# A change to a kernel

A Trainium2 kernel in Tile for eight cores. Each change is traced through the code before it is run; then its result is given, and at the end why.

## The inputs

From the reference program:

~~~python
D_MODEL = 2048
BATCH = 1
SEQ = 512
DEPTH = 2
MIX_WIDTH = D_MODEL
EPS = 1e-6
BLOCK = 128
NEG = -1e30
SWA_WIDTH = MIX_WIDTH // 2
SWA_HEAD_DIM = 64
SWA_Q_HEADS = SWA_WIDTH // SWA_HEAD_DIM
SWA_KV_HEADS = 2
SWA_GROUP = SWA_Q_HEADS // SWA_KV_HEADS
WINDOW = 128
MLA_WIDTH = MIX_WIDTH - SWA_WIDTH
MLA_V_DIM = 128
MLA_HEADS = MLA_WIDTH // MLA_V_DIM
MLA_NOPE_DIM = 128
MLA_ROPE_DIM = 64
MLA_QK_DIM = MLA_NOPE_DIM + MLA_ROPE_DIM
Q_LORA_RANK = 384
KV_LORA_RANK = 256
ROPE_THETA = 10000.0
A_Q = SWA_Q_HEADS * SWA_HEAD_DIM
A_KV = SWA_KV_HEADS * SWA_HEAD_DIM
A_GATE = SWA_WIDTH
B_GATE = MLA_WIDTH
IN_WIDTH = A_Q + 2 * A_KV + A_GATE + Q_LORA_RANK + KV_LORA_RANK + MLA_ROPE_DIM + B_GATE
DEPTH_2 = 1
N_META = 16
SB_HEADS = 8
SB_HEAD_DIM = D_MODEL // 16
SB_WIDTH = SB_HEADS * SB_HEAD_DIM
POOL_WINDOWS = (2, 4, 8, 16)
POOL_GROUPS = len(POOL_WINDOWS)
POOL_WIDTH = D_MODEL // 2
POOL_GROUP_DIM = POOL_WIDTH // POOL_GROUPS
Q_BLOCK = 128
RMS_EPS = 1e-6
def setup_float32(seed=0):
    out = dict(first_inputs(seed))
    for name, value in second_inputs(seed + 1).items():
        if name != "x":
            out[name + "_2"] = value
    return out
def setup_float32(seed=0):
    import zlib
    import numpy as np
    out = dict(_drawn_inputs(seed))
    spreads = {}
    factors = {'attn_norm_g': 6.916,
     'swa_sinks': 3.745,
     'q_a_norm_g': 8.0,
     'kv_a_norm_g': 8.0,
     'meta_tokens_2': 4.388,
     'norm_gain_2': 5.622,
     'final_gain_2': 2.845}
    for name, (base, spread) in spreads.items():
        noise = np.random.default_rng([zlib.crc32(name.encode()), seed]).standard_normal(out[name].shape)
        drawn = base * np.exp(spread * noise) if base else spread * noise
        out[name] = __import__('jax').numpy.asarray(drawn.astype(out[name].dtype))
    for name, factor in factors.items():
        out[name] = (out[name] * factor).astype(out[name].dtype)
    return out
def setup_inputs():
    return {k: jnp.asarray(v).astype(jnp.bfloat16) for k, v in setup_float32(0).items()}
~~~

## The kernel

This version passes the check below. Parts that the changes do not touch are left out, as marked.

~~~python
import numpy as np
import concourse.bass as bass
from concourse import mybir
BF = mybir.dt.bfloat16
F16 = mybir.dt.float16
F32 = mybir.dt.float32
I16 = mybir.dt.int16
AF = mybir.ActivationFunctionType
OP = mybir.AluOpType
AX = mybir.AxisListType
DBG = None
GROUPS = [list(range(8))]
S = 512
NEG = -1e30
XS = 2.0 ** -6
YS = 2.0 ** -6
def input_shard_spec():
    return {}
def _tables():
    p = np.arange(128)
    core = np.zeros((8, 128, 16), np.float32)
    selk = np.zeros((8, 128, 192), np.float16)
# ... lines 23 to 59 left out
    return dict(core=core, selk=selk, rope=rope, swa=swa, dup=dup, im=im)
def kernel(tc, ins, outs):
    nc = tc.nc
    out = outs[0]
    T = {k: nc.inline_tensor(v, name="tbl_" + k) for k, v in _tables().items()}
    pid = nc.sync.partition_id()
    V, A, PE, G, SY = nc.vector, nc.scalar, nc.tensor, nc.gpsimd, nc.sync
    ds = bass.ds
    grow = (pid * 128) & 768
    def dump(name, ap):
        if DBG is None:
            return
        t = nc.dram_tensor("dbg_" + name, list(ap.shape), ap.dtype)
        nc.sync.dma_start(out=t[:], in_=ap)
        DBG.append("dbg_" + name)
    from contextlib import ExitStack
    es = ExitStack()
    with es:
        cp = es.enter_context(tc.tile_pool(name="const", bufs=1))
        wp = es.enter_context(tc.tile_pool(name="wts", bufs=1))
        bp = es.enter_context(tc.tile_pool(name="big", bufs=3))
        kp = es.enter_context(tc.tile_pool(name="keep", bufs=1))
        wk = es.enter_context(tc.tile_pool(name="work", bufs=2))
        wk8 = es.enter_context(tc.tile_pool(name="work8", bufs=7))
        wk4 = es.enter_context(tc.tile_pool(name="work4", bufs=10))
        sm = es.enter_context(tc.tile_pool(name="small", bufs=4))
        pacc = es.enter_context(tc.tile_pool(name="pacc", bufs=3, space=bass.MemoryType.PSUM))
        psc = es.enter_context(tc.tile_pool(name="psc", bufs=2, space=bass.MemoryType.PSUM))
        ppt = es.enter_context(tc.tile_pool(name="ppt", bufs=2, space=bass.MemoryType.PSUM))
        py = es.enter_context(tc.tile_pool(name="py", bufs=1, space=bass.MemoryType.PSUM))
        def acc_tile():
            return pacc.tile([128, 512], F32, name="acc")
        def sc_tile():
            return psc.tile([128, 512], F32, name="sc")
        def big_tile(shape, dt):
            n = 1
            for d in shape[1:]:
                n *= d
            return bp.tile(shape, dt, name="big")
        x = ins["x"][0]
        pg = nc.gpsimd.partition_id()
        im = cp.tile([128, 256], F32, name="im")
        rows0 = cp.tile([16, 128], BF, name="rows0")
        A.dma_start(out=rows0[:], in_=ins["attn_norm_g"][0].rearrange("(s p) -> s p", p=128))
        A.dma_start(out=im[:, 0:128], in_=T["im"][:, 0:128])
        rowsq = cp.tile([10, 128], BF, name="rowsq")
        A.dma_start(out=rowsq[0:6, :], in_=ins["q_a_norm_g"].rearrange("l (s p) -> (l s) p", p=128))
        A.dma_start(out=rowsq[6:10, :], in_=ins["kv_a_norm_g"].rearrange("l (s p) -> (l s) p", p=128))
        xn = big_tile([128, 4, 2048], BF)
        xr = x.rearrange("(t p) c -> p t c", p=128)
        def load_x(c):
            SY.dma_start(out=xn[:, :, 512 * c:512 * (c + 1)], in_=xr[:, :, 512 * c:512 * (c + 1)])
        def after(inst, pre):
            if pre is not None:
                tc.add_manual_dep(inst.ins, pre.ins.name,
                                  mybir.DependencyInfo(mybir.DependencyClass.Sync, mybir.DependencyReason.DATA),
                                  reason="hold prefetch")
        def wtile(name, src, ncol, nk=16, pre=None):
            t = wp.tile([128, nk, ncol], BF, name=name)
            after(SY.dma_start(out=t[:], in_=src.rearrange("(k p) c -> p k c", p=128)), pre)
            return t
        w_in = ins["w_in"]
        W = {}
        def load_sh(l, pre=None):
            off = ((pid * 128 + 1280) & 2047) + 1024
            W["sh", l] = wtile("w_sh%d" % l, w_in[l][:, ds(off, 128)], 128, pre=pre)
        def load_qa(l, pre=None):
            W["qa", l] = wtile("w_qa%d" % l, w_in[l][:, ds(pid * 128, 128)], 128, pre=pre)
        def load_b(l, pre=None):
            wq = wp.tile([128, 3, 256], BF, name="w_qb%d" % l)
            src = ins["w_q_b"][l].rearrange("(k p) c -> p k c", p=128)
            after(SY.dma_start(out=wq[:, :, 0:192], in_=src[:, :, ds(pid * 192, 192)]), pre)
            W["qb", l] = wq
            W["kvb", l] = wtile("w_kvb%d" % l, ins["w_kv_b"][l][:, ds(pid * 256, 256)], 256, 2, pre=pre)
        def load_ga(l, pre=None):
            W["ga", l] = wtile("w_ga%d" % l, w_in[l][:, ds(pid * 128 + 1280, 128)], 128, pre=pre)
        def load_gb(l, pre=None):
            W["gb", l] = wtile("w_gb%d" % l, w_in[l][:, ds(pid * 128 + 3008, 128)], 128, pre=pre)
        def load_out(l, pre=None):
            W["out", l] = wtile("w_out%d" % l, ins["w_out"][l][:, ds(pid * 256, 256)], 256, pre=pre)
# ... lines 140 to 143 left out
        core = cp.tile([128, 16], F32, name="core")
# ... lines 145 to 147 left out
        selk = cp.tile([128, 192], F16, name="selk")
        SY.dma_start(out=selk[:], in_=T["selk"][ds(pid, 1), :, :].rearrange("o p c -> (o p) c"))
        dup = cp.tile([128, 256], F16, name="dup")
        SY.dma_start(out=dup[:], in_=T["dup"][:])
        rows = cp.tile([32, 128], BF, name="rows")
        vrow = cp.tile([1, 520], BF, name="vrow")
        tmpc = kp.tile([128, 2, 512], F32, name="xnew0")
        swat = tmpc[:, 0, :].rearrange("p (a k) -> p a k", a=2)
        rope = cp.tile([128, 3, S], F32, name="rope")
        xo = kp.tile([128, 4, 256], BF, name="xo")
        V.memset(rows[:], 0.0)
        def rows_load(lo, src):
            G.dma_start(out=rows[lo:lo + src.shape[0], :], in_=src)
# ... lines 161 to 165 left out
        def loads_consts(pre):
            after(SY.dma_start(out=tmpc[:, 1, 0:256], in_=T["im"][:, 128:384]), pre)
            after(SY.dma_start(out=swat, in_=T["swa"][:]), pre)
            after(SY.dma_start(out=im[:, 128:256], in_=T["im"][:, 384:512]), pre)
        def loads_mid0(pre):
            after(SY.dma_start(out=xo[:], in_=xr[:, :, ds(pid * 256, 256)]), pre)
            load_out(0, pre)
            load_sh(1, pre)
            load_qa(1, pre)
            load_b(1, pre)
            load_ga(1, pre)
            load_gb(1, pre)
            load_out(1, pre)
            load_u(pre)
        w2 = ins["w_in_2"][0]
        B = {}
        def wtile2(name, off, ncol, pre=None):
            return wtile(name, w2[:, ds(off, ncol)], ncol, pre=pre)
        def load_u(pre):
            B["u"] = wtile2("w_u2", grow + 4096, 256, pre)
            w_pw = wp.tile([128, 2, 128], BF, name="w_pw")
            after(SY.dma_start(out=w_pw[:], in_=ins["pool_w_2"][0].rearrange("g r d -> (g r) d")
                               [ds(grow, 256), ds((pid & 1) * 128, 128)].rearrange("(k p) d -> p k d", p=128)), pre)
            B["pw"] = w_pw
        def loads_mid1(pre):
            B["k"] = wtile2("w_qa0", pid * 128 + 1024, 128, pre)
            B["v"] = wtile2("w_ga0", pid * 128 + 2048, 128, pre)
            B["q"] = wtile2("w_sh0", pid * 128, 128, pre)
            B["ga"] = wtile2("w_gb0", pid * 128 + 3072, 128, pre)
            B["gp"] = wtile2("w_sh1", pid * 128 + 5120, 128, pre)
            B["mp"] = wtile2("w_mp2", pid * 256 + 8192, 256, pre)
        def loads_late(pre):
            B["ma"] = wtile2("w_out0", pid * 256 + 6144, 256, pre)
            B["pu"] = wtile("w_ga1", ins["w_pool_up_2"][0][:, ds(pid * 256, 256)], 256, 8, pre)
            B["au"] = wtile("w_qa1", ins["w_attn_up_2"][0][:, ds(pid * 256, 256)], 256, 8, pre)
            B["o"] = wtile("w_out1", ins["w_out_2"][0][:, ds(pid * 256, 256)], 256, pre=pre)
        ident = im[:, 0:128]
        identb = cp.tile([128, 128], BF, name="identb")
        V.tensor_copy(identb[:], im[:, 0:128])
        identh = cp.tile([128, 128], F16, name="identh")
        V.tensor_copy(identh[:], im[:, 0:128])
        onesf = cp.tile([128, 128], F32, name="onesf")
        V.memset(onesf[:], 1.0)
        zerof = cp.tile([128, 1], F32, name="zerof")
        V.memset(zerof[:], 0.0)
        warm = cp.tile([128, 512], BF, name="warm")
        V.memset(warm[:], 0.0)
        onesb = cp.tile([1, 128], BF, name="onesb")
        V.memset(onesb[:], 1.0)
        mhalf = cp.tile([128, 8], F32, name="mhalf")
        G.memset(mhalf[:], -0.5)
        pw_ = psc.tile([128, 512], F32, name="sc")
        for i in range(14):
            PE.matmul(pw_[:], warm[:, 0:128], warm[:], start=True, stop=True)
        cols = cp.tile([128, 16], F32, name="cols")
        colsq = cp.tile([128, 10], F32, name="colsq")
        cols2 = cp.tile([128, 32], F32, name="cols2")
        pt = psc.tile([128, 16], BF, name="sc")
        PE.transpose(pt[:], rows0[:], identb[0:16, 0:16])
        V.tensor_copy(cols[:], pt[:])
        def order(inst, pre):
            tc.add_manual_dep(inst.ins, pre.ins.name,
                              mybir.DependencyInfo(mybir.DependencyClass.NoSync, mybir.DependencyReason.DATA),
                              reason="queue order")
        def row_loads(pre):
            i_ = G.dma_start(out=vrow[:, 512:516].rearrange("o (l a) -> o l a", l=2), in_=ins["swa_sinks"][:, ds(pg * 2, 2)].unsqueeze(0))
            order(i_, pre)
            rows_load(16, g1r[ds(pg * 2, 2), :])
            rows_load(18, gfr[ds(pg * 2, 2), :])
            rows_load(20, g2r[ds(pg * 2, 2), :])
            rows_load(22, ins["pool_scale_2"][0].rearrange("(s p) -> s p", p=128)[ds(pg, 1), :])
            rows_load(0, g2r)
            G.dma_start(out=vrow[:, 0:256], in_=ins["final_norm_g"][ds(pg * 256, 256)].unsqueeze(0))
            hold["rl"] = G.dma_start(out=vrow[:, 256:512], in_=ins["final_gain_2"][ds(pg * 256, 256)].unsqueeze(0))
        gq = {l: cp.tile([128, 1], F32, name="gq%d" % l) for l in range(2)}
        vb = cp.tile([128, 520], F32, name="vb")
        gown1 = cp.tile([128, 2], F32, name="gown1")
        gown2 = cp.tile([128, 2], F32, name="gown2")
        swab = cp.tile([128, 2, 256], F32, name="swab")
        g2col = cp.tile([128, 2, 2], BF, name="g2col")
        maskb = cp.tile([128, 256], BF, name="maskb")
        def gq_consts():
            pt = psc.tile([128, 10], BF, name="sc")
            PE.transpose(pt[:], rowsq[:], identb[0:10, 0:10])
            first = V.tensor_copy(colsq[:], pt[:])
            for l in range(2):
                t = sm.tile([128, 6], F32, name="gtmp")
                V.tensor_mul(t[:, 0:3], colsq[:, 3 * l:3 * l + 3], core[:, 2:5])
                V.tensor_mul(t[:, 3:5], colsq[:, 6 + 2 * l:8 + 2 * l], core[:, 5:7])
                V.tensor_copy(t[:, 5:6], core[:, 7:8])
                last = V.reduce_sum(gq[l][:], t[:], axis=AX.X)
            return [first, last]
        def late_consts():
            pt = ppt.tile([128, 32], BF, name="pt")
            PE.transpose(pt[:], rows[:], identb[0:32, 0:32])
            V.tensor_copy(cols2[:], pt[:])
            for a, b in ((512, 516), (0, 512)):
                pv = sc_tile()
                PE.matmul(pv[:, 0:b - a], onesb[:], vrow[:, a:b], start=True, stop=True)
                A.copy(vb[:, a:b], pv[:, 0:b - a])
        def late_consts1():
            V.tensor_scalar(gown1[:], cols2[:, 16:18], XS, None, op0=OP.mult)
            for m in range(2):
                V.tensor_copy(g2col[:, m, 0:1], onesf[:, 0:1])
                V.tensor_mul(g2col[:, m, 1:2], cols2[:, 18 + m:19 + m], cols2[:, 18 + m:19 + m])
            V.scalar_tensor_tensor(gown2[:], in0=cols2[:, 18:20], scalar=XS, in1=cols2[:, 20:22], op0=OP.mult, op1=OP.mult)
        def late_consts2(cv):
            for a in range(2):
                cv(V.scalar_tensor_tensor(swab[:, a, :], in0=swat[:, 0, :], scalar=core[:, a:a + 1], in1=swat[:, 1, :],
                                          op0=OP.mult, op1=OP.add))
            cv(V.tensor_copy(maskb[:], tmpc[:, 1, 0:256]))
        def rsqrt4(dst, src, scale, eps):
            t = sm.tile([128, 4], F32, name="rs_t")
            V.tensor_scalar(t[:], src, scale, eps, op0=OP.mult, op1=OP.add)
            G.tensor_tensor(dst, t[:], mhalf[:, 0:4], op=OP.pow)
        def bcast4(name, rs4, mul=1.0, pre_mm=None, cpe=None):
            dg = wk8.tile([128, 4, 128], F32, name="w2")
# ... lines 283 to 291 left out
            bc = kp.tile([128, 512], F32, name=name)
            A.copy(bc[:], pb[:])
            return bc
        def tok_sums(dst, sqs, pre=None, rhs=None):
            rhs = rhs or [onesf[:, 0:1]] * len(sqs)
            w = rhs[0].shape[1]
            ps_ = psc.tile([128, 4 * w], F32, name="sc")
# ... lines 299 to 307 left out
        def warm_mm(ps_, n, pre=None):
            for i in range(n):
                mm = PE.matmul(ps_[:], identb[:], warm[:], start=True, stop=True)
                if i == 0 and pre is not None:
                    order(mm, pre)
        wsc = [wp.tile([128, 16, 256], F16, name=n) for n in ("w_out1", "w_u2", "w_mp2")]
# ... lines 314 to 317 left out
            def __call__(self, inst):
                if self.last is not None:
                    order(inst, self.last)
                self.last = inst
                return inst
        def chain(insts):
            for a_, b_ in zip(insts, insts[1:]):
                order(b_, a_)
        def scale_hi(name, c, eng):
            k = slice(4 * c, 4 * c + 4)
            t = wk8.tile([128, 4, 128], F32, name="w2")
            i_ = eng.tensor_tensor(t[:], W[name, 0][:, k, :], cols[:, k].unsqueeze(2).to_broadcast([128, 4, 128]), op=OP.mult)
            return t, i_, A.copy(H0[name][:, k, :], t[:])
        def scale_lo(name, c, t, eng):
            k = slice(4 * c, 4 * c + 4)
            return eng.tensor_tensor(L0[name][:, k, :], t[:], H0[name][:, k, :], op=OP.subtract)
        xT = big_tile([128, 16, 512], BF)
        seqv, seqp, seqa = [], [], []
        def xpose(c):
            for s in range(4 * c, 4 * c + 4):
                tp = (ppt, psc)[s % 2].tile([128, 512], BF, name=("pt", "sc")[s % 2])
                for t in range(4):
                    mm = PE.transpose(tp[:, t * 128:(t + 1) * 128], xn[:, t, s * 128:(s + 1) * 128], identb[:])
                    seqp.append(mm)
                seqv.append(V.tensor_copy(xT[:, s, :], tp[:]))
        ss0 = kp.tile([128, 4, 4], F32, name="ss0")
        rse0 = kp.tile([128, 4], F32, name="rse0")
        def x_square(c, t):
            junk = wk4.tile([128, 512], BF, name="w1")
            return A.activation(junk[:], xn[:, t, 512 * c:512 * (c + 1)], AF.Square, accum_out=ss0[:, t, c:c + 1])
        hold = {}
        sh0 = acc_tile()
        def sh_part(c, tab, first=False, last=False):
            for k in range(4 * c, 4 * c + 4):
                seqp.append(PE.matmul(sh0[:], tab["sh"][:, k, :], xT[:, k, :], start=(first and k == 4 * c), stop=(last and k == 4 * c + 3)))
        ts = {}
        def hi_(name, c, eng):
            ts[name, c], i_, a_ = scale_hi(name, c, eng)
            seqa.append(a_)
            if eng is V:
                seqv.append(i_)
            return i_
        def lo_(name, c, eng):
            i_ = scale_lo(name, c, ts[name, c], eng)
            if eng is V:
                seqv.append(i_)
# ... lines 364 to 390 left out
            i_ = G.tensor_tensor(H0["ga"][:, k, :], W["ga", 0][:, k, :], cols[:, k].unsqueeze(2).to_broadcast([128, 4, 128]), op=OP.mult)
# ... lines 392 to 396 left out
        def x_stats(pre_mm, cpe):
            for i, (c, t) in enumerate(sq_next):
                if i < 3:
                    order(x_square(c, t), hold["sq"])
                else:
                    junk = wk4.tile([128, 512], BF, name="w1")
                    xs = xn[:, t, 512 * c:512 * (c + 1)]
                    order(V.tensor_tensor_reduce(junk[:], xs, xs, 1.0, 0.0, OP.mult, OP.add, ss0[:, t, c:c + 1]), seqv[-1])
            ssum0 = sm.tile([128, 4], F32, name="ssum0")
            V.reduce_sum(ssum0[:], ss0[:], axis=AX.X)
            rsqrt4(rse0[:], ssum0[:], 1.0 / 2048, 1e-6)
            return bcast4("bc", rse0, pre_mm=pre_mm, cpe=cpe)
        def own_x():
            xres = kp.tile([128, 2, 512], F32, name="xres0")
            for m in range(2):
                tp = psc.tile([128, 512], BF, name="sc")
                for t in range(4):
                    PE.transpose(tp[:, t * 128:(t + 1) * 128], xo[:, t, m * 128:(m + 1) * 128], identb[:])
                A.copy(xres[:, m, :], tp[:])
            return xres
        def mm_unit(acc, pairs, first=True, last=True):
            n = len(pairs)
            for i, (w, r) in enumerate(pairs):
                mm = PE.matmul(acc, w, r, start=(first and i == 0), stop=(last and i == n - 1))
            return mm
        def split_unit(acc, pairs, n0, mid):
            mm = mm_unit(acc, pairs[:n0], True, False)
            r = mid(mm)
            mm_unit(acc, pairs[n0:], False, True)
            return r
        def gate_in(acc, bc):
            h = wk8.tile([128, 512], F32, name="w2")
            V.tensor_mul(h[:], acc[:], bc[:])
            return h
        def gate_out(h, name, on_pool=False):
            t = wk8.tile([128, 512], F32, name="w2")
            A.activation(t[:], h[:], AF.Tanh, scale=0.5)
            g = kp.tile([128, 512], F32, name=name)
            if on_pool:
                G.tensor_tensor(t[:], t[:], h[:], op=OP.mult)
                G.tensor_tensor(g[:], t[:], h[:], op=OP.add)
            else:
                V.scalar_tensor_tensor(g[:], in0=t[:], scalar=1.0, in1=h[:], op0=OP.add, op1=OP.mult)
            return g
        def gate(acc, bc, name):
            return gate_out(gate_in(acc, bc), name)
        def transpose_p(P_, nblk, src_w=128):
            pt = ppt.tile([128, nblk, 128], F16, name="pt")
            for i in range(nblk):
                PE.transpose(pt[:, i, :], P_[i], identh[:])
            o = wk4.tile([128, 4, 128], F16, name="w1")
            V.tensor_copy(o[:, 0:nblk, :], pt[:])
            return o
        def layer(l, units, rse, make_bc, dual, xres, gown, last):
# ... lines 451 to 453 left out
            if l == 0:
                acc = sh0
            else:
                acc, acq = acc_tile(), acc_tile()
                mm_unit(acc[:, 0:256], units("sh", 0))
                mm_unit(acq[:, 0:256], units("qa", 0))
                mm_unit(acc[:, 256:512], units("sh", 1))
            nh = 1024 if dual else 512
            mine = kp.tile([128, nh], F16, name="mine_c")
            A.activation(mine[:, 0:512], acc[:], AF.Copy, scale=gq[l][:])
            if dual:
                seqv.append(V.scalar_tensor_tensor(mine[:, 512:1024], in0=acc[:], scalar=gq[l][:], in1=mine[:, 0:512],
                                                   op0=OP.mult, op1=OP.subtract))
                for c in range(1, 4):
                    lo_("qa", c, V)
                chain(seqv[-5:])
            sq = wk8.tile([128, 512], F32, name="w2")
            hold["sq"] = A.activation(sq[:], acc[:], AF.Square)
            msum = kp.tile([128, 4], F32, name="msum")
            if l == 0:
                acc = acc_tile()
                lastmm = split_unit(acc[:], units("qa"), 16, lambda mm: tok_sums(msum[:], [sq[:]], mm))
            else:
                acc = acq
                lastmm = split_unit(acc[:, 256:512], units("qa", 1), 14, lambda mm: tok_sums(msum[:], [sq[:]], mm))
            np_ = nh // 512
            ec = big_tile([128, np_, 8, 512], F16)
            esum = kp.tile([128, 8, 4], F32, name="esum")
# ... lines 482 to 491 left out
            if l == 0:
                late_consts()
            cv, cpe = Chain(), Chain()
            qdt = F32 if dual else F16
            parts = [0, 1] if dual else [0]
            def slot(s, part):
                return ec[:, part, s, :]
            def mmc(acc, pairs):
                n = len(pairs)
                for i, (w, r) in enumerate(pairs):
                    cpe(PE.matmul(acc, w, r, start=(i == 0), stop=(i == n - 1)))
            qa = kp.tile([128, 512], qdt, name="qa")
            rb = []
            def rope_bc(pre=None):
                for j in range(2):
                    r = wk8.tile([128, 512], F32, name="w2")
                    i_ = G.tensor_tensor(r[:], rope[:, 1 + j, :], bc[:], op=OP.mult)
                    if pre is not None:
                        order(i_, pre)
                    rb.append(r)
                return i_
            def qa_evict():
                return V.scalar_tensor_tensor(qa[:], in0=acc[:], scalar=0.125, in1=bc[:], op0=OP.mult, op1=OP.mult)
            def gate_late(name_):
                ag = acc_tile()
                for h in range(2):
                    mm_unit(ag[:, 256 * h:256 * h + 256], units(name_, h))
                g = kp.tile([128, 512], F32, name="g" + name_)
                A.copy(g[:], ag[:])
                return g
            def gate_end(g, pre=None):
                i_ = G.tensor_tensor(g[:], g[:], bc[:], op=OP.mult)
                if pre is not None:
                    order(i_, pre)
                t = wk8.tile([128, 512], F32, name="w2")
                A.activation(t[:], g[:], AF.Tanh, scale=0.5)
                G.tensor_tensor(t[:], t[:], g[:], op=OP.mult)
                G.tensor_tensor(g[:], t[:], g[:], op=OP.add)
            if l == 1:
                bc = make_bc()
                qa_evict()
                rope_bc()
                ga = gate_late("ga")
            qn = kp.tile([128, 512], qdt, name="qn")
            def q_nope():
                aq = acc_tile()
                mmc(aq[:], [(wq[:, k, 0:128], slot(k, a)) for a in parts for k in range(3)])
                A.copy(qn[:], aq[:])
            if l == 0:
                bc = make_bc(q_nope, cpe)
            else:
                q_nope()
            cv(hold["dg"])
            rw = kp.tile([128, 2, 4], F32, name="rw")
            for j, w_ in enumerate((384, 256)):
                cv(V.scalar_tensor_tensor(rw[:, j, :], in0=rse[:], scalar=1.0 / w_, in1=rse[:], op0=OP.mult, op1=OP.mult))
            lat = kp.tile([128, 2, 4], F32, name="lat")
            cv(V.tensor_tensor(lat[:], esum[:, 0:4:3, :], esum[:, 1:5:3, :], op=OP.add))
            cv(V.tensor_tensor(lat[:, 0, :], lat[:, 0, :], esum[:, 2, :], op=OP.add))
            cv(V.tensor_tensor(lat[:], lat[:], rw[:], op=OP.mult))
            cv(V.tensor_scalar(lat[:], lat[:], 1e-6, None, op0=OP.add))
            for j in (1, 0):
                lat_end = G.tensor_tensor(lat[:, j, :], lat[:, j, :], mhalf[:, 0:4], op=OP.pow)
            if l == 0:
                late_consts2(cv)
            rkv = lat[:, 1, :]
            cv(V.tensor_tensor(rkv, rkv, rse[:], op=OP.mult))
            dgk = kp.tile([128, 4, 128], F32, name="xres0")
            cv(V.tensor_tensor(dgk[:], ident.unsqueeze(1).to_broadcast([128, 4, 128]), rkv.unsqueeze(2).to_broadcast([128, 4, 128]), op=OP.mult))
            aq = acc_tile()
            mmc(aq[:], [(wq[:, k, 128:256], slot(k, a)) for a in parts for k in range(3)])
            qr = kp.tile([128, 512], qdt, name="qr")
            cv(V.tensor_mul(qr[:], aq[:], rope[:, 0, :]))
            if l == 0:
                cv(qa_evict())
            if l == 0:
                i_ = rope_bc(lat_end)
                for c in range(4):
                    k = slice(4 * c, 4 * c + 4)
                    order(G.tensor_tensor(H0["gb"][:, k, :], W["gb", 0][:, k, :], cols[:, k].unsqueeze(2).to_broadcast([128, 4, 128]), op=OP.mult), i_)
            ak = acc_tile()
            mmc(ak[:], [(selk[:, 0:128], slot(6, a)) for a in parts])
            ka = kp.tile([128, 512], qdt, name="ka")
            cv(V.tensor_mul(ka[:], ak[:], bc[:]))
            pv = ppt.tile([128, 4, 64], F32, name="pt")
            for t in range(4):
                mmc(pv[:, t, :], [(slot(7, 0)[:, t * 128:(t + 1) * 128], selk[:, 128:192])])
            (loads_mid0, loads_mid1)[l](cpe.last)
            va = kp.tile([128, 4, 64], F16, name="va")
            pb = ppt.tile([128, 512], F32, name="pt")
            mmc(pb[:], [(onesf[:], dgk[:].rearrange("p t j -> p (t j)"))])
            bkv = kp.tile([128, 512], F32, name="bkv")
            A.copy(bkv[:], pb[:])
            qs = kp.tile([128, 4], F32, name="qs")
            cv(V.scalar_tensor_tensor(qs[:], in0=lat[:, 0, :], scalar=192.0 ** -0.5, in1=rse[:], op0=OP.mult, op1=OP.mult))
            nqs = kp.tile([128, 4], F32, name="nqs")
            cv(V.scalar_tensor_tensor(nqs[:], in0=lat[:, 0, :], scalar=-(192.0 ** -0.5), in1=rse[:], op0=OP.mult, op1=OP.mult))
            for t in range(4):
                A.activation(va[:, t, :], pv[:, t, :], AF.Copy, scale=rse[:, t:t + 1])
            if l == 0:
                late_consts1()
            ysw = kp.tile([128, 512], F16, name="ysw")
            sink = vb[:, 512 + 2 * l:514 + 2 * l]
            swa_p = []
            def swa_scores(n):
                k0 = 0 if n else 128
                sc = wk8.tile([128, 2, 257], F32, name="w2")
                cv(V.tensor_copy(sc[:, :, 256:257], sink.unsqueeze(2)))
                mx = sm.tile([128, 2], F32, name="mx")
                for a in range(2):
                    pscr = psc.tile([128, 256], F32, name="sc")
                    mmc(pscr[:, k0:256], [(qa[64 * a:64 * a + 64, n * 128:(n + 1) * 128],
                                           ka[64 * a:64 * a + 64, n * 128 - 128 + k0:(n + 1) * 128])])
                    cv(V.tensor_tensor_reduce(sc[:, a, k0:256], pscr[:, k0:256], swab[:, a, k0:256], 1.0, sink[:, a:a + 1],
                                              OP.add, OP.max, mx[:, a:a + 1]))
                nm = sm.tile([128, 2], F32, name="nm")
                cv(V.tensor_scalar(nm[:], mx[:], -1.0, None, op0=OP.mult))
                P_ = wk4.tile([128, 2, 264], F16, name="w1")
                su = sm.tile([128, 2], F32, name="su")
                for a in range(2):
                    A.activation(P_[:, a, k0:257], sc[:, a, k0:257], AF.Exp, bias=nm[:, a:a + 1], accum_out=su[:, a:a + 1])
                swa_p.append((n, k0, P_, su))
            k1 = acc_tile()
            mmc(k1[:], [(dup[0:64, 0:128], slot(5, a)[0:64, :]) for a in parts])
            k1c = wk8.tile([128, 512], F32, name="w2")
            cv(V.tensor_mul(k1c[:], k1[:], rb[0][:]))
            swa_scores(0)
            k2 = acc_tile()
            mmc(k2[:], [(dup[0:64, 128:256], slot(5, a)[0:64, :]) for a in parts])
            k2c = wk8.tile([128, 512], F32, name="w2")
            cv(V.tensor_mul(k2c[:], k2[:], rb[1][:]))
            ak = acc_tile()
            mmc(ak[:], [(wkv[:, k, 0:128], slot(3 + k, a)) for a in parts for k in range(2)])
            kn = kp.tile([128, 512], qdt, name="kn")
            cv(V.tensor_mul(kn[:], ak[:], bkv[:]))
            kr = kp.tile([128, 512], qdt, name="kr")
            cv(V.tensor_tensor(kr[:], k1c[:], k2c[:], op=OP.add))
# ... lines 629 to 632 left out
            vm = kp.tile([128, 4, 128], F16, name="vm")
            for t in range(4):
                mm_unit(pv[:, t * 128:(t + 1) * 128],
                        [(slot(3 + k, 0)[:, t * 128:(t + 1) * 128], wkv[:, k, 128:256]) for k in range(2)])
            for t in range(4):
                A.activation(vm[:, t, :], pv[:, t * 128:(t + 1) * 128], AF.Copy, scale=rkv[:, t:t + 1])
            if l == 1:
                gate_end(ga, lat_end)
            yml = kp.tile([128, 512], F16, name="yml")
            mla_p = []
            for i in range(4):
                w_ = 128 * (i + 1)
                pscr = acc_tile()
                q_ = slice(i * 128, (i + 1) * 128)
                PE.matmul(pscr[:, 0:w_], qn[:, q_], kn[:, 0:w_], start=True, stop=False)
                PE.matmul(pscr[:, 0:w_], qr[:, q_], kr[:, 0:w_], start=False, stop=False)
                PE.matmul(pscr[:, w_ - 128:w_], identb[:], maskb[:, 0:128], start=False, stop=True)
                mx = sm.tile([128, 1], F32, name="mmx")
                V.reduce_max(mx[:], pscr[:, 0:w_], axis=AX.X)
                V.tensor_mul(mx[:], mx[:], nqs[:, i:i + 1])
                P_ = wk4.tile([128, 512], F16, name="w1")
                su = sm.tile([128, 1], F32, name="msu")
                A.activation(P_[:, 0:w_], pscr[:, 0:w_], AF.Exp, bias=mx[:], scale=qs[:, i:i + 1], accum_out=su[:])
                mla_p.append((i, w_, q_, P_, su))
            if l == 1:
                gb = gate_late("gb")
                gate_end(gb)
            if l == 0:
                acc = acc_tile()
                mm_unit(acc[:], units("ga"))
                ga = gate(acc, bc, "gga")
            ypa = py.tile([128, 512], F32, name="yps")
            for n, k0, P_, su in swa_p:
                rc = sm.tile([128, 2], F32, name="rc")
                V.reciprocal(rc[:], su[:])
                for a in range(2):
                    V.tensor_scalar(P_[:, a, k0:256], P_[:, a, k0:256], rc[:, a:a + 1], None, op0=OP.mult)
                blks = [(a, kb) for a in range(2) for kb in ((0, 1) if n else (1,))]
                pt = transpose_p([P_[:, a, kb * 128:(kb + 1) * 128] for a, kb in blks], len(blks))
                for a in range(2):
                    mine_b = [(i, kb) for i, (aa, kb) in enumerate(blks) if aa == a]
                    for j, (i, kb) in enumerate(mine_b):
                        PE.matmul(ypa[64 * a:64 * a + 64, n * 128:(n + 1) * 128], va[:, n - 1 + kb, :], pt[:, i, :],
                                  start=(j == 0), stop=(j == len(mine_b) - 1))
            V.scalar_tensor_tensor(ysw[:], in0=ypa[:], scalar=YS, in1=ga[:], op0=OP.mult, op1=OP.mult)
            yps = py.tile([128, 512], F32, name="yps")
            for i, w_, q_, P_, su in mla_p:
                rc = sm.tile([128, 1], F32, name="mrc")
                V.reciprocal(rc[:], su[:])
                V.tensor_scalar(P_[:, 0:w_], P_[:, 0:w_], rc[:], None, op0=OP.mult)
                pt = transpose_p([P_[:, kb * 128:(kb + 1) * 128] for kb in range(i + 1)], i + 1)
                for kb in range(i + 1):
                    PE.matmul(yps[:, q_], vm[:, kb, :], pt[:, kb, :], start=(kb == 0), stop=(kb == i))
            if l == 0:
                acc = acc_tile()
                mm_unit(acc[:], units("gb"))
                gb = gate(acc, bc, "ggb")
            for c0 in (0, 256):
                V.scalar_tensor_tensor(yml[:, c0:c0 + 256], in0=yps[:, c0:c0 + 256], scalar=YS, in1=gb[:, c0:c0 + 256],
                                       op0=OP.mult, op1=OP.mult)
            if l == 0:
                xres = own_x()
            else:
                combine_mm()
                meta_mm()
# ... lines 698 to 706 left out
            xnew = kp.tile([128, 2, 512], F32, name="xnew%d" % l)
            if last:
                hsr = hold["hsr"] = kp.tile([128, 4, 256], F32, name="xres0")
            ns = 8 if last else 4
            mx_ = [kp.tile([128, 528], F16, name="mx%d" % h)[:, 0:512] for h in range(2)]
            msum = kp.tile([128, ns], F32, name="msum2")
            accs = {(h, m): (psc if (h, m) == (1, 1) else pacc).tile([128, 256], F32, name="sc" if (h, m) == (1, 1) else "acc")
                    for h in range(2) for m in range(2)}
            hc = [slice(256 * h, 256 * h + 256) for h in range(2)]
            def out_part(h, m, y):
                src = ey[0][:, :, hc[h]] if y == 0 else ey[1 + h]
                return mm_unit(accs[h, m][:], [(wo[:, 8 * y + s, 128 * m:128 * m + 128], src[:, s, :]) for s in range(8)],
                               first=(y == 0), last=(y == 1))
            for h in range(2):
                for m in range(2):
                    out_part(h, m, 0)
            wt = ppt.tile([128, 512], F32, name="pt")
            ex = big_tile([128, 2, 8, 512], F16)
            e2 = kp.tile([128, 8, ns], F32, name="e2")
            ps_ = py.tile([128, ns], F32, name="yps")
            w_ = ns // 4
            sqs = {}
            with tc.collective(replica_groups=GROUPS, shared_outs=[ex[:], e2[:]], sems=3) as cc:
                inc = []
                for h in range(2):
                    for m in range(2):
                        lastmm = out_part(h, m, 1)
                    for m in range(2):
                        V.scalar_tensor_tensor(xnew[:, m, hc[h]], in0=accs[h, m][:], scalar=0.5 / YS, in1=xres[:, m, hc[h]],
                                               op0=OP.mult, op1=OP.add)
                        A.activation(mx_[h][:, hc[m]], xnew[:, m, hc[h]], AF.Copy, scale=gown[:, m:m + 1])
                    inc.append(cc.remote_dma_broadcast_einops(ex[:, h, :, :], mx_[h], remote_sem=cc.sems[h], repeat="R p f -> S p R f"))
                    for m in range(2):
                        sq = sqs[h, m] = wk8.tile([128, 256], BF, name="w2")
# ... lines 741 to 749 left out
                if last:
                    for m in range(2):
                        pt = psc.tile([128, 4, 128], F32, name="sc")
# ... lines 753 to 765 left out
        def gathered_sum(e2, j=0, n=1):
            t = sm.tile([128, 4], F32, name="gsum")
            V.reduce_sum(t[:], e2[:].rearrange("p s (t j) -> p j t s", j=n)[:, j], axis=AX.X)
            return t
        def units0(name):
            p_ = [(H0[name][:, k, :], xT[:, k, :]) for k in range(16)]
            if L0[name] is not None:
                p_ += [(L0[name][:, k, :], xT[:, k, :]) for k in range(16)]
            return p_
        hmt = kp.tile([128, 16, 16], F16, name="hmt")
        def meta():
            mtt = kp.tile([128, 4, 256], BF, name="xo")
            mt, hm = mtt[:, 0, :], mtt[:, 1, :].bitcast(F16)
            SY.dma_start(out=mt, in_=ins["meta_tokens_2"].rearrange("t (c f) -> (t c) f", c=8))
            mst = kp.tile([128, 2], F32, name="mst")
            junk = wk4.tile([128, 512], BF, name="w1")
            V.tensor_tensor_reduce(junk[:, 0:256], mt, mt, 1.0, 0.0, OP.mult, OP.add, mst[:, 0:1])
            pm = psc.tile([128, 1], F32, name="sc")
# ... lines 784 to 787 left out
            pm = psc.tile([128, 2, 128], F16, name="sc")
# ... lines 789 to 794 left out
        kmeta = kp.tile([128, 16], F16, name="kmeta")
        umeta = kp.tile([128, 16], F32, name="umeta")
        vmeta = kp.tile([16, 128], F16, name="vmeta")
        def combine_t():
            uT = hold["uT"] = big_tile([128, 2, 2048], BF)
            for c in range(4):
                for j in range(2):
                    pt = ppt.tile([128, 4, 128], BF, name="pt")
                    for k in range(4):
                        PE.transpose(pt[:, k, :], B["u"][:, 4 * c + k, 128 * j:128 * j + 128], identb[:])
                    V.tensor_copy(uT[:, j, 512 * c:512 * c + 512], pt[:].rearrange("p k f -> p (k f)"))
        def combine_mm():
            uT = hold["uT"]
            wc = B["wc"] = B["u"][:].bitcast(F16)[:, :, 0:128]
            for c in range(4):
                acc = acc_tile()
                for k in range(4):
                    mm_unit(acc[:, 128 * k:128 * k + 128], [(uT[:, j, 512 * c + 128 * k:512 * c + 128 * k + 128], B["pw"][:, j, :]) for j in range(2)])
                A.copy(wc[:, 4 * c:4 * c + 4, :], acc[:].rearrange("p (k f) -> p k f", k=4))
        def meta_mm():
            wc = B["wc"]
            pmm = psc.tile([128, 2, 16], F32, name="sc")
            for j, w_ in enumerate((B["k"][:], wc)):
                mm_unit(pmm[:, j, :], [(w_[:, s, :], hmt[:, s, :]) for s in range(16)])
            V.tensor_copy(kmeta[:], pmm[:, 0, :])
            V.tensor_copy(umeta[:], pmm[:, 1, :])
            pvm = psc.tile([16, 128], F32, name="sc")
            mm_unit(pvm[:], [(hmt[:, s, :], B["v"][:, s, :]) for s in range(16)])
            V.tensor_copy(vmeta[:], pvm[:])
        x1, hi1, e1 = layer(0, units0, rse0, x_stats, True, None, gown1, False)
        dump("x1", x1[:])
        rse1 = kp.tile([128, 4], F32, name="rse1")
        def bc_1():
            rsqrt4(rse1[:], gathered_sum(e1)[:], 1.0 / 2048, 1e-6)
            V.tensor_scalar(rse1[:], rse1[:], 1.0 / XS, None, op0=OP.mult)
            return bcast4("bc", rse1)
        def units1(name, h):
            return [(W[name, 1][:, k, :], r) for k, r in hi1[h]]
        x2, hi2, e1 = layer(1, units1, rse1, bc_1, False, x1, gown2, True)
        dump("x2", x2[:])
        t1 = sm.tile([128, 4], F32, name="t1")
        V.tensor_scalar(t1[:], gathered_sum(e1, 0, 2)[:], 1.0 / 2048, 1e-6, op0=OP.mult, op1=OP.add)
        t2 = sm.tile([128, 4], F32, name="t2")
        V.tensor_scalar(t2[:], gathered_sum(e1, 1, 2)[:], 1.0 / 2048, None, op0=OP.mult)
        V.scalar_tensor_tensor(t2[:], in0=t1[:], scalar=1e-6, in1=t2[:], op0=OP.mult, op1=OP.add)
        r12 = kp.tile([128, 4], F32, name="r12")
        G.tensor_tensor(r12[:], t2[:], mhalf[:, 0:4], op=OP.pow)
        r1 = kp.tile([128, 4], F32, name="r1")
        G.tensor_tensor(r1[:], t1[:], mhalf[:, 0:4], op=OP.pow)
        def gate2(acc, bc, name):
            h = wk8.tile([128, 512], F32, name="w2")
            V.tensor_mul(h[:], acc[:], bc[:])
            t = wk8.tile([128, 512], F32, name="w2")
            A.activation(t[:], h[:], AF.Sigmoid)
            g = kp.tile([128, 512], F32, name=name)
            V.tensor_mul(g[:], t[:], h[:])
            return g
        kT = kp.tile([128, 528], F16, name="mx1")
        V.tensor_copy(kT[:, 0:16], kmeta[:])
        mixed = kp.tile([128, 528], F32, name="mine_c")
        V.tensor_copy(mixed[:, 0:16], umeta[:])
        wc = B["wc"]
        def unit2(w_):
            acc = acc_tile()
            for h in range(2):
                half2(acc, w_, h)
            return acc
        def half2(acc, w_, h):
            return mm_unit(acc[:, 256 * h:256 * h + 256], [(w_[:, k, :], r) for k, r in hi2[h]])
        qT = kp.tile([128, 512], F16, name="ysw")
        acc, ack = acc_tile(), acc_tile()
# ... lines 866 to 872 left out
        vT = kp.tile([128, 512], F16, name="yml")
        acc = unit2(B["v"][:])
        V.tensor_mul(vT[:], acc[:], bc2[:])
        pt = ppt.tile([128, 4, 128], F16, name="pt")
        for t in range(4):
            PE.transpose(pt[:, t, :], vT[:, t * 128:(t + 1) * 128], identh[:])
        v2 = kp.tile([128, 4, 128], F16, name="vm")
        A.copy(v2[:], pt[:])
        Ps = []
        for i in range(4):
# ... lines 883 to 885 left out
            zm = ppt.tile([128, 16], F32, name="pt")
# ... lines 887 to 889 left out
            om = kp.tile([128, 528], F32, name=("qn", "qr", "kr", "kn")[i])
# ... lines 891 to 893 left out
            P_ = wk8.tile([128, 532], F32, name="w2")
# ... lines 895 to 898 left out
        oT = py.tile([128, 512], F32, name="yps")
        for i in range(4):
            w_ = 128 * (i + 1) + 16
            q_ = slice(i * 128, (i + 1) * 128)
            a_ = wk4.tile([128, 528], F16, name="w1")
            V.tensor_sub(a_[:, 0:w_], Ps[i][:, 1:w_ + 1], Ps[i][:, 0:w_])
            ptm = ppt.tile([16, 128], F16, name="pt")
            PE.transpose(ptm[:], a_[:, 0:16], identh[:])
            am = wk.tile([16, 128], F16, name="sb_am")
# ... lines 908 to 912 left out
        acc = unit2(wc)
        V.tensor_mul(mixed[:, 16:528], acc[:], bc2[:])
        s1 = wk8.tile([128, 532], F32, name="w2")
        V.tensor_add(s1[:, 1:528], mixed[:, 1:528], mixed[:, 0:527])
        s2 = wk8.tile([128, 532], F32, name="w2")
        V.scalar_tensor_tensor(s2[:, 3:528], in0=s1[:, 1:526], scalar=core[:, 8:9], in1=s1[:, 3:528], op0=OP.mult, op1=OP.add)
        s3 = wk8.tile([128, 532], F32, name="w2")
        V.scalar_tensor_tensor(s3[:, 7:528], in0=s2[:, 3:524], scalar=core[:, 9:10], in1=s2[:, 7:528], op0=OP.mult, op1=OP.add)
        s4 = wk8.tile([128, 532], F32, name="w2")
        V.scalar_tensor_tensor(s4[:, 16:528], in0=s3[:, 8:520], scalar=core[:, 10:11], in1=s3[:, 16:528], op0=OP.mult, op1=OP.add)
        pl = wk8.tile([128, 512], F32, name="w2")
        V.scalar_tensor_tensor(pl[:], in0=s4[:, 16:528], scalar=core[:, 11:12], in1=mixed[:, 16:528], op0=OP.mult, op1=OP.subtract)
        acc = unit2(B["gp"][:])
        gp = gate2(acc, bc2, "gga")
        psc5 = kp.tile([128, 1], F32, name="psc5")
        V.tensor_scalar(psc5[:], cols2[:, 22:23], YS, None, op0=OP.mult)
        opl = kp.tile([128, 512], F16, name="opl")
        V.scalar_tensor_tensor(opl[:], in0=pl[:], scalar=psc5[:], in1=gp[:], op0=OP.mult, op1=OP.mult)
        acc = unit2(B["ga"][:])
        ga2 = gate2(acc, bc2, "ggb")
        oat = kp.tile([128, 512], F16, name="xo")
# ... lines 934 to 943 left out
        for p_, (t0, t1) in enumerate(((0, 384), (384, 512))):
            n = t1 - t0
            sg = {}
            for nm_ in ("mp", "ma"):
                for m in range(2):
# ... lines 949 to 954 left out
                    g = kp.tile([128, 512], F32, name={"mp0": "ka", "mp1": "qa", "ma0": "qn", "ma1": "kn"}["%s%d" % (nm_, m)])
# ... lines 956 to 958 left out
            mg = wk8.tile([128, 2, n], F16, name="w2")
            tps = []
            for m in range(2):
                acc = acc_tile()
                mm_unit(acc[:, 0:n], [(B["pu"][:, s, 128 * m:128 * m + 128], eo[:, 0, s, t0:t1]) for s in range(8)])
                t = wk8.tile([128, 512], F32, name="w2")
                V.tensor_mul(t[:, 0:n], acc[:, 0:n], sg["mp", m][:, 0:n])
                tps.append(t)
            for m in range(2):
                acc = acc_tile()
                mm_unit(acc[:, 0:n], [(B["au"][:, s, 128 * m:128 * m + 128], eo[:, 1, s, t0:t1]) for s in range(8)])
                t = wk8.tile([128, 512], F32, name="w2")
# ... lines 971 to 978 left out
        fin = [wk4.tile([128, 258], I16, name="w1") for t in range(4)]
        eft = big_tile([128, 4, 8, 258], I16)
        fo = big_tile([128, 4, 8, 256], BF)
        def final_part(t, pre=None):
            e, o_ = (em[0], t * 128) if t < 3 else (em[1], 0)
            acc = pacc.tile([128, 256], F32, name="acc")
            mm_unit(acc[:], [(e[:, s, m, o_:o_ + 128], B["o"][:, 2 * s + m, :]) for m in range(2) for s in range(8)])
            hs = wk8.tile([128, 256], F32, name="w2")
            i_ = V.scalar_tensor_tensor(hs[:], in0=acc[:], scalar=1.0 / YS, in1=hold["hsr"][:, t, :], op0=OP.mult, op1=OP.add)
            if pre is not None:
                order(i_, pre)
            junk = wk8.tile([128, 256], F32, name="w2")
            A.activation(junk[:], hs[:], AF.Square, accum_out=fin[t][:, 256:258].bitcast(F32))
            V.scalar_tensor_tensor(fin[t][:, 0:256].bitcast(F16), in0=hs[:], scalar=XS, in1=vb[:, 256:512], op0=OP.mult, op1=OP.mult)
        def final_out(t):
            ef = eft[:, t, :, :]
            fs = sm.tile([128, 1], F32, name="fs")
            V.reduce_sum(fs[:], ef[:, :, 256:258].bitcast(F32).rearrange("p r o -> p o r"), axis=AX.X)
            V.tensor_scalar(fs[:], fs[:], XS * XS / 2048, 1e-6 * XS * XS, op0=OP.mult, op1=OP.add)
            fr = sm.tile([128, 1], F32, name="fr")
            G.tensor_tensor(fr[:], fs[:], mhalf[:, 0:1], op=OP.pow)
            i_ = V.tensor_scalar(fo[:, t, 0:6, :], ef[:, 0:6, 0:256].bitcast(F16), fr[:], None, op0=OP.mult)
            A.activation(fo[:, t, 6:8, :], ef[:, 6:8, 0:256].bitcast(F16), AF.Copy, scale=fr[:])
            SY.dma_start(out=out[0, t * 128:(t + 1) * 128, :], in_=fo[:, t, :, :].rearrange("p r c -> p (r c)"))
            return i_
        def send(cc, t):
            return cc.remote_dma_broadcast_einops(eft[:, t, :, :], fin[t][:], remote_sem=cc.sems[t], repeat="R p f -> S p R f")
# ... lines 1006 to 1018 left out
~~~

## The check

Each version is built for the chip and then run in the instruction-level simulator with its race detector on. The run must end, and the outputs must be finite and agree with the reference within bounds. A version can fail by a data race, a semaphore race, a deadlock, NaN or inf, wrong values, a read of memory that it has not written, or a refusal by the build. The simulator fills memory that was never written with NaN and refuses most reads of bytes that still belong to an earlier tile. Tile gives a tile its slot at its first write; tiles of one tag take their slots in the order in which the code first writes them, while other ready work may be reordered; a deadlock over slots is found when the kernel is built. The race detector takes semaphore waits and drains, with what follows from them, as order. Queue order serves between TensorE's matmuls and transposes, except in the row-tile case below; on another engine it does not order a compute instruction's write after an earlier compute instruction's read, whatever the distance. It also counts as data races, when nothing orders them, two engines on one PSUM bank and 32-partition quadrant, reads included; two matmuls from different row tiles of one tiling mode into one bank and quadrant; and two Pool instructions in which different Q7 cores both read or both write the same 16 partitions, the cores being counted from each operand's start partition. A wait on an engine's compute instruction covers its earlier compute instructions. Most reads of SBUF or PSUM bytes last written under another tensor's name are refused, padding included.

## Change 1, to the kernel above

~~~diff
--- before.py
+++ after.py
@@ -440,12 +440,12 @@
             return g
         def gate(acc, bc, name):
             return gate_out(gate_in(acc, bc), name)
-        def transpose_p(P_, nblk, src_w=128):
+        def transpose_p(P_, nblk, on_act=False):
             pt = ppt.tile([128, nblk, 128], F16, name="pt")
             for i in range(nblk):
                 PE.transpose(pt[:, i, :], P_[i], identh[:])
             o = wk4.tile([128, 4, 128], F16, name="w1")
-            V.tensor_copy(o[:, 0:nblk, :], pt[:])
+            (A.copy if on_act else V.tensor_copy)(o[:, 0:nblk, :], pt[:])
             return o
         def layer(l, units, rse, make_bc, dual, xres, gown, last):
             wq, wkv = W["qb", l], W["kvb", l]
@@ -531,7 +531,6 @@
                 bc = make_bc()
                 qa_evict()
                 rope_bc()
-                ga = gate_late("ga")
             qn = kp.tile([128, 512], qdt, name="qn")
             def q_nope():
                 aq = acc_tile()
@@ -598,11 +597,12 @@
                 sc = wk8.tile([128, 2, 257], F32, name="w2")
                 cv(V.tensor_copy(sc[:, :, 256:257], sink.unsqueeze(2)))
                 mx = sm.tile([128, 2], F32, name="mx")
+                ps2 = psc.tile([128, 2, 256], F32, name="sc")
                 for a in range(2):
-                    pscr = psc.tile([128, 256], F32, name="sc")
-                    mmc(pscr[:, k0:256], [(qa[64 * a:64 * a + 64, n * 128:(n + 1) * 128],
+                    mmc(ps2[:, a, k0:256], [(qa[64 * a:64 * a + 64, n * 128:(n + 1) * 128],
                                            ka[64 * a:64 * a + 64, n * 128 - 128 + k0:(n + 1) * 128])])
-                    cv(V.tensor_tensor_reduce(sc[:, a, k0:256], pscr[:, k0:256], swab[:, a, k0:256], 1.0, sink[:, a:a + 1],
+                for a in range(2):
+                    cv(V.tensor_tensor_reduce(sc[:, a, k0:256], ps2[:, a, k0:256], swab[:, a, k0:256], 1.0, sink[:, a:a + 1],
                                               OP.add, OP.max, mx[:, a:a + 1]))
                 nm = sm.tile([128, 2], F32, name="nm")
                 cv(V.tensor_scalar(nm[:], mx[:], -1.0, None, op0=OP.mult))
@@ -625,7 +625,10 @@
             kn = kp.tile([128, 512], qdt, name="kn")
             cv(V.tensor_mul(kn[:], ak[:], bkv[:]))
             kr = kp.tile([128, 512], qdt, name="kr")
-            cv(V.tensor_tensor(kr[:], k1c[:], k2c[:], op=OP.add))
+            if l == 0:
+                cv(V.tensor_tensor(kr[:], k1c[:], k2c[:], op=OP.add))
+            else:
+                G.tensor_tensor(kr[:], k1c[:], k2c[:], op=OP.add)
             swa_scores(1)
             swa_scores(2)
             swa_scores(3)
@@ -636,8 +639,6 @@
                         [(slot(3 + k, 0)[:, t * 128:(t + 1) * 128], wkv[:, k, 128:256]) for k in range(2)])
             for t in range(4):
                 A.activation(vm[:, t, :], pv[:, t * 128:(t + 1) * 128], AF.Copy, scale=rkv[:, t:t + 1])
-            if l == 1:
-                gate_end(ga, lat_end)
             yml = kp.tile([128, 512], F16, name="yml")
             mla_p = []
             for i in range(4):
@@ -655,8 +656,8 @@
                 A.activation(P_[:, 0:w_], pscr[:, 0:w_], AF.Exp, bias=mx[:], scale=qs[:, i:i + 1], accum_out=su[:])
                 mla_p.append((i, w_, q_, P_, su))
             if l == 1:
-                gb = gate_late("gb")
-                gate_end(gb)
+                ga = gate_late("ga")
+                gate_end(ga)
             if l == 0:
                 acc = acc_tile()
                 mm_unit(acc[:], units("ga"))
@@ -680,13 +681,16 @@
                 rc = sm.tile([128, 1], F32, name="mrc")
                 V.reciprocal(rc[:], su[:])
                 V.tensor_scalar(P_[:, 0:w_], P_[:, 0:w_], rc[:], None, op0=OP.mult)
-                pt = transpose_p([P_[:, kb * 128:(kb + 1) * 128] for kb in range(i + 1)], i + 1)
+                pt = transpose_p([P_[:, kb * 128:(kb + 1) * 128] for kb in range(i + 1)], i + 1, True)
                 for kb in range(i + 1):
                     PE.matmul(yps[:, q_], vm[:, kb, :], pt[:, kb, :], start=(kb == 0), stop=(kb == i))
-            if l == 0:
-                acc = acc_tile()
+            acc = acc_tile()
+            if l == 0:
                 mm_unit(acc[:], units("gb"))
-                gb = gate(acc, bc, "ggb")
+            else:
+                for h in range(2):
+                    mm_unit(acc[:, 256 * h:256 * h + 256], units("gb", h))
+            gb = gate(acc, bc, "ggb")
             for c0 in (0, 256):
                 V.scalar_tensor_tensor(yml[:, c0:c0 + 256], in0=yps[:, c0:c0 + 256], scalar=YS, in1=gb[:, c0:c0 + 256],
                                        op0=OP.mult, op1=OP.mult)
~~~

### Trace

1. Hunks in order.
 - `transpose_p`: `src_w` becomes `on_act`, and the copy of `pt` (tag "pt", PSUM) into `o` (tag "w1") may go to ScalarE.
 - Layer 1: the early `ga = gate_late("ga")` is removed.
 - `swa_scores`: two `pscr` tiles [128, 256] F32 become one `ps2` [128, 2, 256] F32, tag "sc". Both matmuls now come first, then both reductions.
 - `kr`: in layer 1 the add moves to GpSimd, outside the `cv` chain.
 - The early `gate_end(ga, lat_end)` is removed. `gate_late("ga")` and `gate_end(ga)` come after the MLA scores, where gb's pair stood.
 - The MLA loop calls `transpose_p` with `True`. Layer 1's gb becomes two half units into one `acc` and then `gate(acc, bc, "ggb")`.

2. `transpose_p`. `A.copy(o[:, 0:nblk, :], pt[:])` reads F16 from PSUM and writes F16 to SBUF. ScalarE may read any dtype from PSUM at an element-aligned address, and the narrow-write rule concerns PSUM outputs only. At i=0 it copies 128 columns, at i=3 it copies 512. The PE transposes and the copy share a bank, but they are connected through `pt`, so Tile places a semaphore. No caller in the printed code passes `src_w`. The swa caller passes two arguments and stays on VectorE. This hunk holds.

3. `ga` in layer 1. Does anything read `ga` between its old place and its new one? The first reader is `V.scalar_tensor_tensor(ysw[:], in0=ypa[:], ..., in1=ga[:], ...)`, which comes after the new `gate_end(ga)`. The name "gga" in `kp` was last read in layer 0. `bc` is made before both places and is still layer 1's. `lat_end` only gave queue order on GpSimd there, and layer 0's `rope_bc(lat_end)` keeps its own use.

4. Is `W["ga", 1]` still intact at the later read? Its slot "w_ga1" is taken again by `B["pu"]` in `loads_late`, whose call is not printed. `loads_mid1(cpe.last)` at l=1 touches w_qa0, w_ga0, w_sh0, w_gb0, w_sh1 and w_mp2, none of which is w_ga1 or w_gb1. The diff shows lines 629 to 632 to begin with the three `swa_scores` calls, so little space is left there for the call. The remaining left-out lines are not guessed at.

5. `swa_scores`, sizes. `ps2` is 2 × 256 × 4 = 2048 bytes per partition, exactly one bank. `a=0` has bytes 0 to 1023 and `a=1` has bytes 1024 to 2047. Each matmul writes 128 partitions, so both touch all four quadrants of the same bank.

6. `swa_scores(0)`: k0 = 128.
 - a=0: `ps2[:, 0, 128:256]` from `qa[0:64, 0:128]` and `ka[0:64, 0:128]`, with operands starting at partition 0.
 - a=1: `ps2[:, 1, 128:256]` from `qa[64:128, 0:128]` and `ka[64:128, 0:128]`, with operands starting at partition 64.
 For n=2, k0 = 0 and the columns are 256 wide, with `ka` columns 128 to 384. For n=3 they are 256 to 512. The row starts are always 0 and 64. Does `start=True` of a=1 harm a=0's data? It clears the written bits of the bank, not the data, and a=0 is already a finished single-matmul group. The values would stand.

7. Which array tiles do the two matmuls use? The Trainium skill's TensorE page states that the row tile follows from where `lhsT` and `rhs` start in SBUF. Both contract over 64 partitions, starting at 0 and 64, with 128 output columns. These are two row tiles of one tiling mode, and they can run at the same time in the array. The PSUM page says that different row tiles may not access one bank at the same time and that software must keep them apart; two such writes raise a collision or give silently wrong sums.

8. What orders the second matmul after the first? `mmc` passes both through `cpe`, and `Chain.__call__` uses `order(inst, self.last)`, a dependency of class `NoSync`: queue order on TensorE only. Tile's own bank tracking gives two TensorE instructions queue order only, and that is not enough across row tiles. Could a wait of the a=1 matmul cover the a=0 one? Its inputs `qa` and `ka` are the tiles the a=0 matmul has already waited for, and the "sc" slot was obtained at the tile's first write, by a=0. The VectorE reductions that read `ps2` come after both matmuls and give a=1 nothing to wait for.

9. How did the old form keep them apart? Each `pscr` was its own tile of the "sc" tag with two buffers, and two live tiles never share a bank. The a=0 and a=1 matmuls wrote different banks, and reuse of a slot passed through VectorE's read. With `ps2` that separation is gone for all four n, in both layers. In layer 0 `qa` is F32 and in layer 1 F16; the row starts are the same. This suspicion reaches a failure: an unordered pair of writes in one bank and quadrant, found on every schedule, first in layer 0 at `swa_scores(0)`.

10. Reductions. `V.tensor_tensor_reduce` reads `ps2[:, a, ...]` from PSUM and `swab` from SBUF, which is a single PSUM tensor input. Tile makes it wait for the matmuls. No separate fault.

11. `kr` on GpSimd. `k1c` and `k2c` are F32 in SBUF and `kr` is F16 in SBUF in layer 1; there is no PSUM operand. All start at partition 0, so each Q7 core writes the partitions it reads. The PE consumer `kr[:, 0:w_]` gets a semaphore wait. Leaving the `cv` chain loses only a queue order.

12. gb in layer 1. `units("gb", h)` returns 16 pairs for each half, writing columns 0:256 and 256:512 of one `acc`, in sequence with full 128-row operands and thus without partial row tiles. The second half's `start` clears bits after the first group is complete. `gate` writes "ggb" in `kp`, the name that `"g" + "gb"` gave before, so `yml`'s read has its writer. `h` and `t` from "w2" (7 buffers) are taken as layer 0 takes them, and `rb`, `k1c` and `k2c` have had their last reads by then. No slot cycle appears.

13. Weighing. The other hunks close on printed lines, apart from the unseen place of `loads_late`. The `ps2` pair is met in every run, in layer 0's first window block: row tiles 0 and 64 write one bank and the same quadrants with queue order only. The forecast is a data race reported on PSUM between those two matmuls, before any later value is compared.

Verdict before the run: it fails with a data race (chance of passing: 4 in 100).

### Result

The version failed with a data race.

~~~text
concourse.bass_interp.WorkerRaceCondition: Worker process crashed during simulation: 3 (exit code 1), 4 (exit code 1), 6 (exit code 1), 7 (exit code 1), 8 (exit code 1)
Worker 3 raised bass_rust.PsumBankConflict: PSUM bank conflict (core 2): PE WRITE(sc_629) and the earlier PE WRITE(sc_629) both use PSUM bank 4, partitions 0-31, and nothing orders them: the earlier instruction is PE instruction #341 and engine PE is only synchronized with PE instructions through #327. PSUM collision: two Tensor Engine matmuls from different row tiles (stationary operands at SBUF partitions 0 and 64, tiling mode 64x128) write the same PSUM bank quadrant (partitions 0-127 and 0-127) without ordering. The PE array runs different row tiles of one tiling mode concurrently; on trn2 [cut]
Prior Instruction I-630 :  PE Matmult wait:S[DVE_88]>=78 out=[dt.float32@sc_629_set+128:[[512, 128], [1, 128]]] in=[dt.float32@ka_573_set:[[512, 64], [1, 128]], dt.float32@qa_500_set:[[512, 64], [1, 128]]] start_tensor_calc=True stop_tensor_calc=True tile_size=(64, 128) tile_position=(0, 0)  layer=timed_kernel
Current Instruction I-631 :  PE Matmult out=[dt.float32@sc_629_set+384:[[512, 128], [1, 128]]] in=[dt.float32@ka_573_set+32768:[[512, 64], [1, 128]], dt.float32@qa_500_set+32768:[[512, 64], [1, 128]]] start_tensor_calc=True stop_tensor_calc=True tile_size=(64, 128) tile_position=(64, 0)  update:S[PE_88]+=2 layer=timed_kernel
Prior Instruction Traceback:
File "kernel.py", line 828, in kernel
x1, hi1, e1 = layer(0, units0, rse0, x_stats, True, None, gown1, False)
File "kernel.py", line 618, in layer
swa_scores(0)
File "kernel.py", line 602, in swa_scores
mmc(ps2[:, a, k0:256], [(qa[64 * a:64 * a + 64, n * 128:(n + 1) * 128],
File "kernel.py", lin
~~~

## Trying a fix

Step 8 found it. I-630, row tile (0, 0), is PE instruction #341; I-631, row tile (64, 0), writes the same bank 4 through `sc_629`, yet is synchronized only through #327. The repair must supply separate banks: one "sc" tile for each `a`, which keeps both matmuls ahead of both reductions.

~~~diff
--- before.py
+++ after.py
@@ -598,10 +598,10 @@
                 cv(V.tensor_copy(sc[:, :, 256:257], sink.unsqueeze(2)))
                 mx = sm.tile([128, 2], F32, name="mx")
-                ps2 = psc.tile([128, 2, 256], F32, name="sc")
+                ps2 = [psc.tile([128, 256], F32, name="sc") for a in range(2)]
                 for a in range(2):
-                    mmc(ps2[:, a, k0:256], [(qa[64 * a:64 * a + 64, n * 128:(n + 1) * 128],
+                    mmc(ps2[a][:, k0:256], [(qa[64 * a:64 * a + 64, n * 128:(n + 1) * 128],
                                            ka[64 * a:64 * a + 64, n * 128 - 128 + k0:(n + 1) * 128])])
                 for a in range(2):
-                    cv(V.tensor_tensor_reduce(sc[:, a, k0:256], ps2[:, a, k0:256], swab[:, a, k0:256], 1.0, sink[:, a:a + 1],
+                    cv(V.tensor_tensor_reduce(sc[:, a, k0:256], ps2[a][:, k0:256], swab[:, a, k0:256], 1.0, sink[:, a:a + 1],
                                               OP.add, OP.max, mx[:, a:a + 1]))
                 nm = sm.tile([128, 2], F32, name="nm")
~~~

Two live tiles never share a bank, so the two row tiles write apart, and each reuse waits for a VectorE reduction. In the code both "sc" tiles are now written before the first reduction; no printed "sc" tile stays live across that point, so a deadlock is unlikely. PSUM space is unchanged. The first fault could hide one in layer 1, most likely a left-out `loads_late` placed before the delayed `units("ga", h)` or `units("gb", h)`. Chance of passing: 86 in 100.

The patched version passed the check.

The run confirms that one "sc" tile for each `a` cures the fault; the patched version was not run on a chip. It puts no wait between the two matmuls, and in the code both still stand ahead of both reductions. Separate banks were not the only repair: a semaphore wait that orders the second matmul after the first would also keep them apart. It gives up the single `ps2` tile: one window takes both "sc" buffers, as before the change, so the next window's first matmul waits for a reduction of this one. The forecast's worry over `loads_late` guessed at left-out lines. For the check, no other printed place needs mending.

## Why change 1 failed

The deciding rule is that queue order on TensorE does not serve across row tiles of one tiling mode that write one bank and quadrant. It stands in the check's text and on the Trainium skill's PSUM page. Before the change, a separate `pscr` for each `a` protected these lines. A chip would be harmed too (not run): that page gives error 1004 for such writes at four or more fp32 columns, and these write 128.

The trace in hindsight. The trace's forecast was right, for the right cause. Steps 5 to 8 decided it, and they hold; the message confirms the place, layer 0 at `swa_scores(0)`.

Step 4 left the call of `loads_late` open. The patched version keeps the late `ga`, `kr` on GpSimd, `A.copy` in `transpose_p` and the new gb form, so its pass settles those doubts for the check only, and for the hunks together. No second fault showed, and the trace had named none.

To carry over. When matmuls write one PSUM bank and 32-partition quadrant, as after a merge of per-head PSUM tiles, check whether they are different row tiles of one tiling mode, such as 64-row operands that start at partitions 0 and 64. Queue order on TensorE does not keep those apart; they need separate banks or quadrants, or a wait or an explicit drain between them.
